# A change to a kernel

A Trainium2 kernel in raw Bass. Each change is traced through the code before it is run; then its result is given, and at the end why.

## The inputs

From the reference program:

~~~python
D_MODEL = 1024
BATCH = 1
SEQ = 256
DEPTH = 1
N_META = 16
POOL_WINDOWS = (2, 4, 8, 16)
N_POOL_GROUPS = 4
POOL_WIDTH = D_MODEL
POOL_GROUP_DIM = POOL_WIDTH // N_POOL_GROUPS
DN_HEADS = 8
DN_HEAD_DIM = 128
DN_WIDTH = DN_HEADS * DN_HEAD_DIM
CONV_WIDTH = 4
CHUNK = 64
N_EXPERT_GROUPS = 4
EXPERTS_PER_GROUP = 8
N_EXPERTS = N_EXPERT_GROUPS * EXPERTS_PER_GROUP
TOP_K_IN_GROUP = 2
D_FF_EXPERT = 512
NORM_EPS = 1e-6
PROJ_SPLITS = [POOL_WIDTH, POOL_WIDTH + 3 * DN_WIDTH, POOL_WIDTH + 4 * DN_WIDTH,
               POOL_WIDTH + 4 * DN_WIDTH + DN_HEADS, POOL_WIDTH + 4 * DN_WIDTH + 2 * DN_HEADS,
               POOL_WIDTH + 4 * DN_WIDTH + 2 * DN_HEADS + D_MODEL]
PROJ_COLS = POOL_WIDTH + 4 * DN_WIDTH + 2 * DN_HEADS + 2 * D_MODEL
kernel_name = "hybrid_pool_gdn_hiermoe_block"
~~~

The reference program's inputs, by name, type and shape:

~~~text
x: float32 [1, 256, 1024]
meta_tokens: float32 [16, 1024]
norm_mix_w: float32 [1, 1024]
w_in: float32 [1, 1024, 7184]
conv_w: float32 [1, 4, 3072]
pool_w: float32 [1, 4, 256, 256]
pool_scale: float32 [1, 1024]
a_log: float32 [1, 8]
dt_bias: float32 [1, 8]
dn_norm_w: float32 [1, 128]
w_out: float32 [1, 1024, 1024]
norm_ffn_w: float32 [1, 1024]
router_group_w: float32 [1, 1024, 4]
router_group_b: float32 [1, 4]
router_expert_w: float32 [1, 1024, 32]
router_expert_b: float32 [1, 32]
expert_w_gate: float32 [1, 4, 8, 1024, 512]
expert_w_up: float32 [1, 4, 8, 1024, 512]
expert_w_down: float32 [1, 4, 8, 512, 1024]
norm_final_w: float32 [1024]
~~~

## The kernel

This version passes the check below. Parts that the changes do not touch are left out, as marked.

~~~python
from contextlib import ExitStack
import numpy as np
import concourse.bass as bass
from concourse import mybir
F32 = mybir.dt.float32
F32R = mybir.dt.float32r
I32 = mybir.dt.int32
U32 = mybir.dt.uint32
ALU = mybir.AluOpType
ACT = mybir.ActivationFunctionType
AX = mybir.AxisListType
P = 128
D = 1024
KT = D // P
META = 16
SEQ = 256
TT = SEQ // P
# ... lines 18 to 29 left out
GROUPS = 4
PER_GROUP = 8
EXPERTS = GROUPS * PER_GROUP
FF = 512
EPS = 1e-6
NEG = -1e30
COL = {"P": 0, "q": 1024, "k": 2048, "v": 3072, "z": 4096, "gA": 5136, "gB": 6160}
COL_AB = 5120
WIN_SLOTS = 3
HI_SLOTS = 3
CHUNK = 4096
SLOTS = 64
PASSES = -(-SEQ // SLOTS)
DESK = 6192
CONSTS = {n: i + 1 for i, n in enumerate(["ones", "ident", "eps", "abz", "masks", "mups", "kqv_zero"])}
RINGS = 3
PAIRS = EXPERTS // 2
QUADS = EXPERTS // 4
PARTS = 4
ROOMS = 2
WIDE = 4 * SLOTS
LOOK = EXPERTS - 8
EARLY = [(1, 0), (1, 1), (1, 2)]
RING_AT = [0, 1, 8, 2, 6, 7, 3, 4, 5]
# ... lines 54 to 60 stand in the diff
ROW_CONV, ROW_MIX, ROW_POOL, ROW_DN, ROWS = 0, 96, 104, 112, 113
FIRST_PIECE = 13
PIECE_STEP = 3
TILE_ORDER = ("v0 P0 k0 q0 k1 q1 v1 P1 gA1 gA0 gB0 z0 P3 k2 q2 k3 v2 P2 z1 q3 "
              "v3 z2 gB1 q4 v4 gB2 gA3 k4 q5 k5 gA2 gB3 z3 v5 z4 P4 gB4 P5 k6 gB5 "
              "q6 v6 z5 z6 gA5 v7 q7 gA4 k7 gB6 P6 gB7 gA6 P7 z7 gA7")
TILES = [(n[:-1], int(n[-1])) for n in TILE_ORDER.split()]
TILE_OF = {t: n for n, t in enumerate(TILES)}
PIECE_AT = {n: (i // 4, i % 4) for i, n in enumerate(range(FIRST_PIECE, FIRST_PIECE + 12 * PIECE_STEP, PIECE_STEP))}
POOL_PARTS = 4
POOL_LO = {0} | {n for n, (t, j) in enumerate(TILES) if t in ("P", "gA") and 5 <= n < len(TILES) - 2}
PERIOD = 39.9
CLOSE = 4
TURN = 3.1
LEVEL = 0.31
TURN_OVER = 0.09
STAY = 5.3
SHIFT = {
    "mixhi": -0.8, "mixlo": -28.5, "round": 7.1, "lo": 1.2, "proj": 1.1, "take": 8.7, "taps": -3.7, "silu": 15.9, "zg": -23.7,
    "window": -12.1, "m": -3.3, "mix": -33.4, "gam": -2.9, "rel": -5.2, "darg": -1.8, "dexp": 8.0, "sq": 4.5, "nn": 7.1,
    "norm": -71.8, "dm": 6.3, "G": 7.7, "KT": 3.0, "VT": 2.8, "ab": -1.4, "base": 8.4, "qkdt": -1.0, "kb": -2.6,
# ... lines 82 to 88 left out
def plan():
# ... lines 90 to 100 left out
    for n, (t, j) in enumerate(TILES):
# ... lines 102 to 267 left out
    def give(key):
# ... lines 269 to 276 left out
    while events:
        now = min(events)[0]
        while events and min(events)[0] <= now + 1e-9:
# ... lines 280 to 284 left out
            elif kind == "done":
                o = ops[k]
                for f in o["frees"]:
                    b = holds.pop(f)
                    left_banks.add(b)
# ... lines 290 to 296 left out
        for e in engines:
# ... lines 298 to 317 left out
            if k[0] == "outk" and k[1] == 0:
                for half in range(2):
                    b = 2 * k[2] + half
# ... lines 321 to 323 left out
            if o["gets"]:
                give(o["gets"])
            if "also" in o:
                give(o["also"])
# ... lines 328 to 335 left out
SEQ_OF, WHERE, USES, _, _, _ = plan()
OT_AT = {step[1:]: n + 1 for n, step in enumerate(s for s in SEQ_OF["pool"] if s[0] == "mask")}
TF_AT = {step[1:]: n + 1 for n, step in enumerate(s for s in SEQ_OF["dve"] if s[0] == "tf")}
MIXHI_AT = {step[1]: n + 1 for n, step in enumerate(s for s in SEQ_OF["act"] if s[0] == "mixhi")}
LO_AT = {}
for _eng, _name in (("dve", "wlo"), ("pool", "wlo_pool")):
    for _i, _s in enumerate(s for s in SEQ_OF[_eng] if s[0] == "lo"):
# ... lines 343 to 345 left out
def build_block(nc, x, meta_tokens, norm_mix_w, w_in, conv_w, pool_w, pool_scale, a_log, dt_bias, dn_norm_w,
# ... lines 347 to 349 left out
    with ctx:
# ... lines 351 to 361 left out
        S = Named()
# ... lines 363 to 366 left out
        rounded = sb("rounded", [P, 2 * HI_SLOTS * D + 2 * KT * L + 2 * KT * 16], F32R)
        room = sb("room", [P, 7 * CHUNK - hall.shape[1] - rounded.shape[1]])
        at = [WIN_SLOTS * D, 0, 0]
        mixer_room = room.shape[1] - CHUNK
        def take(n, rows=P):
# ... lines 372 to 374 left out
        def take_hall(n, rows=P):
# ... lines 376 to 381 left out
        win = room[:, 0:WIN_SLOTS * D].rearrange("p (s k c) -> p s k c", s=WIN_SLOTS, k=KT)
# ... lines 383 to 386 left out
        wlo = take_rounded(HI_SLOTS * D).rearrange("p (s c) -> p s c", s=HI_SLOTS)
        whi = take_rounded(HI_SLOTS * D).rearrange("p (s c) -> p s c", s=HI_SLOTS)
# ... lines 389 to 392 left out
        def chunks(n, rows=CH):
# ... lines 394 to 396 left out
        hn = room[:, at[0]:at[0] + 3 * D].rearrange("p (i d) -> p i d", i=3)
# ... lines 398 to 410 left out
        late = aliased("late", [P, TT * D])
        xlo = sb("xlo", [P, TT, D], F32R)
# ... lines 413 to 418 left out
        give = sb("give", [P, TT * P], F32R)
        desk_at = [0]
        def lay(shape, rows=P):
# ... lines 422 to 441 left out
        poolw = spare[:, 0:D].rearrange("p (g a c) -> p g a c", g=2, a=2)
        merged = aliased("merged", [P, KT, SEQ])
        ysb = aliased("ysb", [P, D])
        ylo = sb("ylo", [P, D], F32R)
        yhi = sb("yhi", [P, D], F32R)
        x0 = aliased("x0", [P, TT, D])
        xhi = sb("xhi", [P, TT, D], F32R)
# ... lines 449 to 451 left out
        wfin = spare[:, 0:D]
# ... lines 453 to 471 left out
        def plane(i, rows=CH, n=24):
            return small[0:rows, i, 0:n]
        def plane3(i, rows=CH):
# ... lines 475 to 479 left out
        pb = [banks[:, i, :] for i in range(8)]
# ... lines 481 to 491 left out
        Gd = spare[0:CH, D:D + LP].rearrange("p (c t) -> p c t", c=NC_)
        xgT = lay_bench([ROOMS, KT, WIDE])
        rt = bench[:, KT * WIDE:KT * WIDE + TT * 18 * 32].rearrange("p (a b c) -> p a b c", a=TT, b=18)
        xres = bench[:, 0:TT * D].rearrange("p (i d) -> p i d", i=TT)
        junk2 = bench[:, KT * WIDE + TT * 18 * 32:KT * WIDE + TT * 18 * 32 + D]
        sgate = lay_bench([FF // 2])
        hmid = lay_bench([2, FF // 4])
        hT = lay_bench([2, P])
        hotw = lay_bench([TT, 2, SLOTS])
        plan = lay_bench([EXPERTS, 2 * TT])
        wslot = lay_bench([2])
        x2T = merged
        kept = merged[:].rearrange("p k t -> p (k t)")
        def turn_bank(n):
            return 4 + n % 3
        routw = spare[:, 0:KT * 36].rearrange("p (k n) -> p k n", k=KT)
        rbias = sb("rbias", [P, 36])
        before, every = give[:, 0:P], give[:, P:2 * P]
        ticks = sb("ticks", [P, TT, EXPERTS], F32R)[:]
        rs = sb("rs", [P, TT, 24])
        ru = sb("ru", [P, TT, 16], U32)
        iota_e = sb("iota_e", [P, EXPERTS])
# ... lines 514 to 520 stand in the diff
        gate_v = expert_w_gate[0].rearrange("g e (p k) f -> (g e) p (k f)", p=P)
        up_v = expert_w_up[0].rearrange("g e (p k) f -> (g e) p (k f)", p=P)
        down_v = expert_w_down[0].rearrange("g e (p j) d -> (g e) p (j d)", p=P)
        def filled(eng, key):
            b, n = WHERE[key]
            eng.wait_ge(full[b], n + 1)
            return pb[b]
        def taken(eng, key):
            b, n = WHERE[key]
            eng.wait_ge(free[b], n + 1)
        def fills(ins, key):
            ins.then_inc(full[WHERE[key][0]], 1)
        def takes(ins, key):
            ins.then_inc(free[WHERE[key][0]], 1)
        def bank(pe, key):
            b, n = WHERE[key]
            if n >= 1:
                pe.wait_ge(free[b], n)
            else:
                pe.wait_ge(S("ulo"), b + 1)
            return pb[b]
# ... lines 542 to 553 left out
        def spread(mask, n=CH):
            return mask.rearrange("p (o t) -> p o t", o=1).to_broadcast([CH, NC_, n])
        def load_chunk(eng, e, c):
            dst = ring[:, RING_AT[3 * (e % RINGS) + c], :]
            src = (gate_v, up_v, down_v)[c][e]
            if e == EXPERTS - 1 and c:
# ... lines 560 to 568 left out
        def overflow(eng, count, one_pass, rest):
            with eng.If(count <= SLOTS):
                rest(False)
            with eng.Else():
                with eng.Fori(1, PASSES) as ps:
                    one_pass(ps)
# ... lines 575 to 577 left out
        def _(sp):
# ... lines 579 to 603 left out
            for step in SEQ_OF["sp"]:
                if step[0] == "land" and WIN_SLOTS <= step[1] < len(TILES):
                    n = step[1]
                    load_tile(n)
                    if n in PIECE_AT:
                        c, part = PIECE_AT[n]
                        rows = slice(32 * part, 32 * part + 32)
# ... lines 611 to 620 left out
                if step[0] == "rout":
                    filled(sp, ("m", HEADS - 1, 1))
                    sp.dma_start(routw[:, :, 0:EXPERTS], router_expert_w[0].rearrange("(p k) n -> p k n", p=P)).then_inc(S("rout_land"), 16)
                    sp.dma_start(routw[:, :, EXPERTS:36], router_group_w[0].rearrange("(p k) n -> p k n", p=P)).then_inc(S("rout_land"), 16)
                    sp.dma_start(rbias[:, 0:EXPERTS], router_expert_b[0:1, :].to_broadcast([P, EXPERTS])).then_inc(S("rout_land"), 16)
                    sp.dma_start(rbias[:, EXPERTS:36], router_group_b[0:1, :].to_broadcast([P, GROUPS])).then_inc(S("rout_land"), 16)
# ... lines 627 to 632 left out
            def one_pass(ps):
                base = EXPERTS * ps
                again = not isinstance(ps, int)
                for e in range(EXPERTS):
                    if e == RINGS and not again:
                        sp.wait_ge(S("logits"), TT)
                        sp.dma_start(wfin, norm_final_w[None, :].to_broadcast([P, D])).then_inc(S("wf_land"), 16)
                    for c, used in enumerate(("gate", "up", "y")):
                        if e >= RINGS:
                            sp.wait_ge(S(used), base + (e - RINGS + 1))
                        elif again:
                            sp.wait_ge(S(used), base)
                        if again or (e and (e, c) not in EARLY):
# ... lines 646 to 648 left out
            with sp.If(count > SLOTS):
                with sp.Fori(1, PASSES) as ps:
                    one_pass(ps)
# ... lines 652 to 657 left out
        def _(act):
# ... lines 659 to 664 left out
            junk = merged[:].rearrange("p k t -> p (k t)")[:, 0:D]
            for n, i in enumerate((2, 0, 1)):
# ... lines 667 to 674 left out
            def round_tile(n):
                if n >= len(TILES) + HI_SLOTS:
                    act.wait_ge(S("wout_used"), n - len(TILES) - HI_SLOTS + 1)
                elif n >= HI_SLOTS:
                    filled(act, ("proj", n - HI_SLOTS))
                act.wait_ge(win_land[n % WIN_SLOTS], 16 * (n // WIN_SLOTS + 1))
                nc.scalar.activation(whi[:, n % HI_SLOTS], win[:, n % WIN_SLOTS].rearrange("p k c -> p (k c)"), ACT.Copy).then_inc(S("whi"), 1)
            def take_tile(n, t, j):
                p = filled(act, ("proj", n))
                if t in "kqv":
# ... lines 685 to 689 left out
                    nc.scalar.activation(acc[:, i, FROM[t]:L], p[:, 0:L - FROM[t]], ACT.Copy, scale=w3).then_inc(S("tap3"), 1)
                elif t == "z":
# ... lines 692 to 694 left out
                elif t == "gB":
# ... lines 696 to 698 left out
                elif t == "gA":
# ... lines 700 to 702 left out
                else:
                    if j >= 2:
                        act.wait_ge(S("pooled"), j // 2 * 2)
                    takes(nc.scalar.activation(pt[:, j % 2, :], p[:, 0:L], ACT.Copy), ("proj", n))
            def copy(dst, key, n, rows=CH, **kw):
                p = filled(act, key)
                takes(nc.scalar.activation(dst, p[0:rows, 0:NC_ * n].rearrange("p (c t) -> p c t", c=NC_), ACT.Copy, **kw), key)
            for step in SEQ_OF["act"]:
                kind = step[0]
                if kind == "uhi":
# ... lines 713 to 716 left out
                    nc.scalar.activation(uhi[:, k, :], pb[k][:, 0:L], ACT.Copy, scale=prmT[:, ROW_MIX + k:ROW_MIX + k + 1]).then_inc(S("uhi"), 1)
# ... lines 718 to 720 left out
                if kind == "abT":
                    p = filled(act, ("abp",))
                    act.wait_ge(S("consts"), CONSTS["abz"])
                    takes(nc.scalar.activation(abT[:, PAD:LP], p[0:16, 0:L], ACT.Copy), ("abp",))
# ... lines 725 to 744 left out
                if kind == "mixhi":
                    k = step[1]
                    act.wait_ge(S("mixed"), k + 1)
                    nc.scalar.activation(mhi[:, k * SEQ:(k + 1) * SEQ], merged[:, k, :], ACT.Copy).then_inc(S("mixhi"), 1)
# ... lines 749 to 773 left out
                if kind == "ac":
# ... lines 775 to 779 left out
                    for r in range(3):
                        rows = slice(32 * r, 32 * r + 32)
                        nc.scalar.activation(Ac[rows, h % 2], Ab[rows, h % 2, :, rows], ACT.Copy).then_inc(S("ac"), 1)
                if kind == "wb":
# ... lines 784 to 786 left out
                    elif h >= 2:
# ... lines 788 to 790 left out
                    takes(nc.scalar.activation((Wd if lv == 5 else Wc)[0:n, h % 2], p[0:n, 0:CH].rearrange("p (c t) -> p c t", c=NC_), ACT.Copy), ("W", h, lv))
# ... lines 792 to 802 left out
                if kind == "o1e":
# ... lines 804 to 807 left out
                    takes(nc.scalar.activation(o1s[:, c - 1, :], p[0:CH, 0:P], ACT.Copy,
# ... lines 809 to 828 left out
            def cast(n):
                k, i = n % KT, n // KT
                act.wait_ge(S("turned"), KT + n + 1)
                nc.scalar.activation(x2T[:, k, i * P:(i + 1) * P], pb[turn_bank(n)][:, 0:P], ACT.Copy, scale=gain[:, k:k + 1]).then_inc(S("uT"), 1)
# ... lines 833 to 850 left out
            for i in range(TT):
                act.wait_ge(S("rinv"), i + 1)
                nc.scalar.activation(xhi[:, i, :], xn[:, i, :], ACT.Copy, scale=rs[:, i, 1:2]).then_inc(S("xhi"), 1)
            act.wait_ge(S("logits"), TT)
            nc.scalar.activation(kept[:, D:2 * D], xres[:, 1, :], ACT.Copy).then_inc(S("kept"), 1)
            warm(ACT.Exp, 1)
            act.wait_ge(S("kept"), 1)
            for part in (0, 2):
                act.wait_ge(S("gathered"), part + 1)
                for k in (2 * part, 2 * part + 1):
                    nc.scalar.activation(xgT[:, 0, k, :], pb[FIRST_BANK[part]][:, (k - 2 * part) * WIDE:(k - 2 * part + 1) * WIDE], ACT.Copy,
# ... lines 862 to 866 left out
                nc.scalar.activation(rs[:, i, 4:5], rs[:, i, 5:6], ACT.Exp).then_inc(S("rexp"), 1)
            def one_pass(ps):
                base = EXPERTS * ps
                again = not isinstance(ps, int)
                for e in range(EXPERTS):
                    n = e + base
                    pair, g = e // 2, e % 2
                    first = e == 0 and not again
                    act.wait_ge(S("gate"), n + 1)
                    if not first:
                        act.wait_ge(S("hmid"), n)
                    nc.scalar.activation(sgate[:], pb[5][:, 0:FF // 2], ACT.Silu).then_inc(S("sgate"), 1)
                    act.wait_ge(S("hTp"), n + 1)
                    if not first:
                        act.wait_ge(S("y"), n)
                    nc.scalar.activation(hT.rearrange("p a b -> p (a b)"), pb[5][:, FF // 2:FF], ACT.Copy).then_inc(S("hT"), 1)
                    last = e == EXPERTS - 1
                    if last and not again:
                        warm(ACT.Sqrt, 3)
                    act.wait_ge(S("y"), n + 1)
                    if g == 0 and not first:
# ... lines 888 to 899 stand in the diff
                    if e == LOOK and not again:
                        counted.append(fullest(act))
            def finish(over):
                junk3 = bench[:, ROOMS * KT * WIDE:ROOMS * KT * WIDE + 512]
                def square(i, half):
                    n = 2 * i + half
                    act.wait_ge(S("experts_done") if over else S("closed"), 1 if over else n + 1)
                    if n:
                        act.wait_ge(S("ms_last"), n)
                    nc.scalar.activation(junk3, pb[n][:], ACT.Square, scale=1.0 / 32.0, accum_out=rs[:, i, 12 + half:13 + half]).then_inc(S("ms_last"), 1)
                def root(i):
                    act.wait_ge(S("ms_sum"), i + 1)
                    nc.scalar.activation(rs[:, i, 15:16], rs[:, i, 14:15], ACT.Sqrt, bias=eps[:]).then_inc(S("rms_last"), 1)
                square(0, 0)
                square(0, 1)
                square(1, 0)
                root(0)
                square(1, 1)
                root(1)
                act.wait_ge(S("inv_last"), 2)
                act.wait_ge(S("gained"), 3)
                nc.scalar.activation(xn[:, 1, 0:512], xn[:, 1, 0:512], ACT.Copy, scale=rs[:, 1, 21:22]).then_inc(S("final_side"), 1)
# ... lines 922 to 927 left out
        def _(pool):
# ... lines 929 to 944 left out
            chain(nc.gpsimd.affine_select(out=negs[:, 0, :], in_=negs[:, 0, :], compare_op=ALU.is_gt, fill=NEG, base=0,
# ... lines 946 to 954 left out
            for lv, b in enumerate(LEVELS[:MASKED]):
# ... lines 956 to 962 left out
            def low_tile(n):
                pool.wait_ge(S("whi"), n + 1)
                w = win[:, n % WIN_SLOTS].rearrange("p k c -> p (k c)")
                for part in range(POOL_PARTS):
                    cols = slice(part * D // POOL_PARTS, (part + 1) * D // POOL_PARTS)
                    ins = nc.gpsimd.tensor_tensor(wlo[:, lo_slot(n), cols], w[:, cols], whi[:, n % HI_SLOTS, cols].bitcast(F32), ALU.subtract)
                ins.then_inc(S("wlo_pool"), 1)
            for r in range(3):
# ... lines 971 to 976 left out
                rows = slice(32 * r, 32 * r + 32)
# ... lines 978 to 992 left out
            def window(j):
# ... lines 994 to 999 left out
                for s in range(g + 1):
# ... lines 1001 to 1004 left out
                    nc.gpsimd.tensor_tensor(dst[:, lo:L], a[:, lo:L], a[:, lo - w:L - w], ALU.add).then_inc(S("win_chain"), 1)
# ... lines 1006 to 1014 left out
            for step in SEQ_OF["pool"]:
# ... lines 1016 to 1020 left out
                if kind == "darg":
# ... lines 1022 to 1025 left out
                    nc.gpsimd.tensor_tensor(Dm[:, h % 2], spread(negs[:, 0, :]), rel[:], ALU.subtract).then_inc(S("darg"), 1)
                    if h >= KQV:
                        filled(pool, ("os", h - KQV, 2))
                    nc.gpsimd.tensor_tensor(DT[:, h % KQV], spread(negs[:, 1, :]), rel[:], ALU.add).then_inc(S("darg"), 1)
# ... lines 1030 to 1035 left out
                if kind == "mask":
# ... lines 1037 to 1042 left out
                    elif h >= 2:
                        filled(pool, ("W", h - 2, lv + 2))
                    mask_blocks(h, lv)
            chain(nc.gpsimd.iota(iota_e[:], pattern=[[1, EXPERTS]], base=0, channel_multiplier=0, allow_small_or_imprecise_dtypes=True))
            chain(nc.gpsimd.iota(iota_g[:], pattern=[[1, GROUPS], [0, PER_GROUP]], base=0, channel_multiplier=0, allow_small_or_imprecise_dtypes=True))
            chain(nc.gpsimd.iota(iota_c[:], pattern=[[1, SLOTS]], base=1, channel_multiplier=0, allow_small_or_imprecise_dtypes=True))
# ... lines 1049 to 1055 left out
        def _(dve):
# ... lines 1057 to 1063 left out
            for n, i in enumerate((2, 0, 1)):
# ... lines 1065 to 1068 left out
                for half in range(2):
                    cols = slice(half * 512, half * 512 + 512)
# ... lines 1071 to 1084 left out
            for step in SEQ_OF["dve"]:
# ... lines 1086 to 1091 left out
                if kind == "xa":
                    p = filled(dve, ("abt",))
                    dve.wait_ge(S("bias_land"), 2 * 16)
                    V.tensor_tensor(plane3(X_), p[0:CH, 0:48].rearrange("p (c n) -> p c n", c=3)[:, :, 0:8], bc8[:, 1:2, :].to_broadcast([CH, 3, 8]),
                                    ALU.add).then_inc(S("xa"), 1)
                    dve.wait_ge(S("xa"), 1)
                if kind == "beta":
                    taken(dve, ("abt",))
                    chain(V.tensor_scalar(plane(BETA_), plane(EB_), 1.0, None, ALU.add))
                    chain(V.reciprocal(plane(BETA_), plane(BETA_)))
                    chain(V.tensor_scalar(plane(NBETA_), plane(BETA_), -1.0, None, ALU.mult))
                if kind == "g":
                    chain(V.tensor_scalar(plane(RL_), plane(X_), 0.0, None, ALU.max))
                    dve.wait_ge(S("lnp"), 1)
                    chain(V.tensor_tensor(plane(SP_), plane(RL_), plane(LN_), ALU.add))
# ... lines 1107 to 1117 left out
                if kind == "taps":
# ... lines 1119 to 1125 left out
                    for tap in (2, 1, 0):
                        sh = 3 - tap
                        f = FROM[t]
                        ins = V.scalar_tensor_tensor(acc[:, i, f + sh:L], p[:, 0:L - f - sh], prmT[:, tap * 24 + col:tap * 24 + col + 1],
                                                     acc[:, i, f + sh:L], ALU.mult, ALU.add)
# ... lines 1131 to 1136 left out
                if kind == "zg":
# ... lines 1138 to 1140 left out
                    V.scalar_tensor_tensor(zs[:, j % 2, :], thB[:, :], 1.0, zs[:, j % 2, :], ALU.add, ALU.mult).then_inc(S("zg"), 1)
                if kind == "norm":
# ... lines 1143 to 1146 left out
                    takes(V.tensor_scalar(sums[:, NC_:2 * NC_], p[0:CH, 0:NC_], EPS, None, ALU.add), ("nn", h))
                    g = filled(dve, ("G", h))
                    chain(V.tensor_tensor(Gd, c3(g[0:CH, 0:LP]), ident[0:CH, 0:CH].rearrange("p (o t) -> p o t", o=1).to_broadcast([CH, NC_, CH]), ALU.mult))
                    chain(V.tensor_reduce(sums[:, 0:NC_], Gd, AX.X, ALU.add))
                    chain(V.tensor_scalar(sums[:, 0:NC_], sums[:, 0:NC_], EPS, None, ALU.add))
# ... lines 1152 to 1176 left out
                if kind == "base":
# ... lines 1178 to 1184 left out
                    chain(V.tensor_tensor(Tc[:, h % 2], Tmp[:, 0], unit.rearrange("p (o t) -> p o t", o=1).to_broadcast([CH, NC_, 32]), ALU.add))
# ... lines 1186 to 1212 left out
                if kind == "uc":
                    h, lv = step[1:]
                    p = filled(dve, ("YT", h, lv))
                    if lv < 3:
                        takes(V.tensor_tensor(Uc[:, h % 2], c3(p[0:CH, 0:CH]), Uc[:, h % 2], ALU.add), ("YT", h, lv))
                    elif lv == 3:
                        if h >= 2:
                            filled(dve, ("wT", h - 2))
                        for r in range(3):
                            rows = slice(32 * r, 32 * r + 32)
                            ins = V.tensor_tensor(Uf[rows, h % 2, :, rows], c3(p[rows, 0:CH]), Uc[rows, h % 2], ALU.add)
# ... lines 1224 to 1227 left out
                if kind == "tf":
# ... lines 1229 to 1232 left out
                    elif lv == 3:
                        if h >= 2:
                            filled(dve, ("YT", h - 2, 5))
                        for r in range(2):
                            rows = slice(32 * r, 32 * r + 32)
# ... lines 1238 to 1241 left out
                if kind == "so":
# ... lines 1243 to 1252 left out
                    else:
                        taken(dve, ("o1", h, c))
                        ins = V.tensor_tensor(osb[:, c, :], p[0:CH, 0:P], o1s[:, c - 1, :], ALU.add)
                        if c == 1:
# ... lines 1257 to 1259 left out
                            takes(V.scalar_tensor_tensor(St[:, 1, :], St[:, 0, :], small[:, CD_, c * 8 + h:c * 8 + h + 1],
                                                         p[:, P:2 * P], ALU.mult, ALU.add), key)
                        else:
                            takes(ins, key)
                if kind == "vn":
# ... lines 1265 to 1268 left out
                    takes(V.scalar_tensor_tensor(vn[:, c - 1, :], p[0:CH, 0:P], -1.0, ub[:, h % 2, c, :], ALU.mult, ALU.add), ("ws", h, c))
# ... lines 1270 to 1279 left out
                if kind == "mix0":
# ... lines 1281 to 1284 left out
                    takes(V.scalar_tensor_tensor(thA[:, d, :], thA[:, d, :], 1.0, p[:, 0:SEQ], ALU.add, ALU.mult), ("m", j, d))
# ... lines 1286 to 1289 left out
                if kind == "mix":
# ... lines 1291 to 1294 left out
                    V.scalar_tensor_tensor(merged[:, ch, :], thA[:, d, :], halfs[:, ch:ch + 1], merged[:, ch, :], ALU.mult, ALU.add).then_inc(S("mixed"), 1)
            for i in range(TT):
                dve.wait_ge(S(f"xres_land{i}"), 16)
                for half in range(2):
                    dve.wait_ge(S("outproj"), i * (1 + half) + 1)
                    V.tensor_tensor(turned(i)[:, 64 * half:64 * half + 64, :], pb[2 * i + half].rearrange("p (q k) -> p q k", k=KT),
                                    xres[:, i, half * 512:(half + 1) * 512].rearrange("p (q k) -> p q k", k=KT), ALU.add).then_inc(S("summed"), 1)
# ... lines 1302 to 1320 left out
            def pick(i):
# ... lines 1322 to 1324 left out
                V.scalar_tensor_tensor(rt[:, i, 0:2, :].rearrange("p a c -> p (a c)")[:, 0:36], pb[7][:, 0:36],
                                       rs[:, i, 1:2], rbias[:], ALU.mult, ALU.add).then_inc(S("logits_read"), 1)
# ... lines 1327 to 1329 left out
                chain(V.tensor_tensor(row(3), iota_g[:], ru[:, i, 0:1].to_broadcast([P, EXPERTS]), ALU.not_equal))
                chain(V.scalar_tensor_tensor(row(4), row(3), NEG, row(0), ALU.mult, ALU.add))
                chain(V.max(row(5)[:, 0:8], row(4)))
                chain(V.max_index(ru[:, i, 8:16], row(5)[:, 0:8], row(4)))
                for k in range(2):
                    counts["dve_chain"] += 1
                    V.tensor_tensor(row(6 + k), iota_e[:], ru[:, i, 8 + k:9 + k].to_broadcast([P, EXPERTS]), ALU.is_equal).then_inc(S("dve_chain"), 1)
                dve.wait_ge(S("dve_chain"), counts["dve_chain"])
                V.tensor_tensor(ticks[:, i, :], row(6), row(7), ALU.add).then_inc(S("picked"), 1)
                dve.wait_ge(S("picked"), i + 1)
            def first_slots(i):
                dve.wait_ge(S("pos"), i + 1)
                V.tensor_tensor(plan[:, :, i], pb[4 + 2 * i][:, 64 * i:64 * i + EXPERTS], ticks[:, i, :].bitcast(F32), ALU.mult).then_inc(S("plan"), 1)
                dve.wait_ge(S("plan"), i + 1)
                V.tensor_tensor(hot[:, i, :].rearrange("p (g s) -> p g s", g=4), iota_c[:].rearrange("p (o s) -> p o s", o=1).to_broadcast([P, 4, SLOTS]),
                                plan[:, 0:4, i:i + 1].to_broadcast([P, 4, SLOTS]), ALU.is_equal).then_inc(S("hot"), 1)
# ... lines 1346 to 1353 left out
            for cols in (slice(0, 3 * D // PARTS), slice(3 * D // PARTS, D)):
# ... lines 1355 to 1360 left out
            def weighed():
                dve.wait_ge(S("rexp"), 2 * TT)
                both(lambda i: V.reciprocal(rs[:, i, 6:7], rs[:, i, 3:4]))
                both(lambda i: V.tensor_scalar(rs[:, i, 7:8], rs[:, i, 4:5], 1.0, None, ALU.add))
# ... lines 1365 to 1368 left out
                both(lambda i: V.scalar_tensor_tensor(plan[:, :, TT + i], rt[:, i, 7, :], rs[:, i, 20:21], rt[:, i, 10, :], ALU.mult, ALU.add))
            def settle():
                dve.wait_ge(S("total"), 1)
                chain(V.max(most[:], pb[7][:, 0:EXPERTS]))
                V.tensor_copy(mosti[:], most[:, 0:1]).then_inc(S("most"), 1)
            def one_pass(ps):
                again = not isinstance(ps, int)
                experts, pairs, parts = EXPERTS * ps, PAIRS * ps, QUADS * PARTS * ps
                def slots_of(q):
                    dve.wait_ge(S("gathered"), parts + q * PARTS)
                    for t in range(TT):
                        ins = V.tensor_tensor(hot[:, t, :].rearrange("p (g s) -> p g s", g=4),
                                              iota_c[:].rearrange("p (o s) -> p o s", o=1).to_broadcast([P, 4, SLOTS]),
                                              plan[:, 4 * q:4 * q + 4, t:t + 1].to_broadcast([P, 4, SLOTS]), ALU.is_equal)
                    ins.then_inc(S("hot"), 1)
                def bring(q, part):
                    n = q * PARTS + part
                    dve.wait_ge(S("gathered"), parts + (n + 1))
                    if part == 0 and (again or q >= ROOMS):
                        dve.wait_ge(S("up"), experts + (4 * q - 4))
                    per = KT // PARTS
                    gains = gain[:, per * part:per * (part + 1)].rearrange("p (k o) -> p k o", o=1)
                    V.tensor_tensor(xgT[:, q % ROOMS, per * part:per * (part + 1), :],
                                    pb[FIRST_BANK[part] if q == 0 and not again else 4][:].rearrange("p (k s) -> p k s", k=per),
                                    gains.to_broadcast([P, per, WIDE]), ALU.mult).then_inc(S("xgT"), 1)
                def lower(i):
                    for half in range(2):
                        cols = slice(half * 512, (half + 1) * 512)
# ... lines 1397 to 1402 stand in the diff
                    dve.wait_ge(S("fewer"), TT * ps)
                if again:
                    slots_of(0)
                    for part in range(PARTS):
                        bring(0, part)
                else:
                    dve.wait_ge(S("kept"), 1)
                    bring(0, 1)
                    bring(0, 3)
                    weigh()
                    weighed()
                    settle()
                for e in range(EXPERTS):
                    q, j, i, g = e // 4, e % 4, e // 2, e % 2
                    if g == 0 and i:
# ... lines 1418 to 1423 stand in the diff
                        dve.wait_ge(S("hTp"), experts + e)
# ... lines 1425 to 1454 stand in the diff
                    cols = slice(half * 512, (half + 1) * 512)
                    dve.wait_ge(S("ms_last"), 2 * i + half + 1)
                    V.tensor_tensor(xn[:, i, cols], pb[2 * i + half][:], wfin[:, cols], ALU.mult).then_inc(S("gained"), 1)
                def total(i):
                    dve.wait_ge(S("ms_last"), 2 * i + 2)
                    V.tensor_tensor(rs[:, i, 14:15], rs[:, i, 12:13], rs[:, i, 13:14], ALU.add).then_inc(S("ms_sum"), 1)
                def inverse(i):
                    dve.wait_ge(S("rms_last"), i + 1)
                    V.reciprocal(rs[:, i, 21:22], rs[:, i, 15:16]).then_inc(S("inv_last"), 1)
                    dve.wait_ge(S("inv_last"), i + 1)
                gained(0, 0)
                gained(0, 1)
                total(0)
                gained(1, 0)
                inverse(0)
                total(1)
                dve.wait_ge(S("gained"), 2)
                V.tensor_scalar(xn[:, 0, :], xn[:, 0, :], rs[:, 0, 21:22], None, ALU.mult).then_inc(S("final"), 1)
                gained(1, 1)
                inverse(1)
# ... lines 1475 to 1481 left out
        def _(pe):
# ... lines 1483 to 1504 left out
            def parts(o, hi, lo, k, lo_at):
                for n, (a, b) in enumerate(((hi, uhi), (hi, ulo), (lo, uhi))):
# ... lines 1507 to 1536 left out
            def per_block(key, product):
                p = bank(pe, key)
                for c in range(NC_):
                    for r in range(3):
                        rows = slice(32 * r, 32 * r + 32)
                        ins = product(p[rows, c * 32:(c + 1) * 32], c, rows)
                fills(ins, key)
            for step in SEQ_OF["pe"]:
# ... lines 1545 to 1602 left out
                if kind == "W":
# ... lines 1604 to 1610 left out
                    if lv < MASKED:
                        per_block(("W", h, lv), lambda o, c, rows: T.matmul(o, Ob[rows, h % 2, lv % 2, c, :], Uc[rows, h % 2, c, :], start=True, stop=True, skip_group_check=True))
                    else:
                        b = LEVELS[lv]
                        low, diag = slice(0, b), slice(b, b + 32)
                        per_chunk(("W", h, lv), b, 32, lambda o, c: T.matmul(o, Ab[diag, h % 2, c, low], Uf[diag, h % 2, c, diag], start=True, stop=True, skip_group_check=True))
                if kind == "YT":
# ... lines 1618 to 1623 left out
                    if lv < MASKED:
                        per_block(("YT", h, lv), lambda o, c, rows: T.matmul(o, Tc[rows, h % 2, c, :], Wc[rows, h % 2, c, :], start=True, stop=True, skip_group_check=True))
                    else:
                        b = LEVELS[lv]
                        low, made = slice(0, b), Wd if lv == 5 else Wc
                        per_chunk(("YT", h, lv), b, 32, lambda o, c: T.matmul(o, Th[low, h % 2, c, low], made[low, h % 2, c, :], start=True, stop=True, skip_group_check=True))
# ... lines 1630 to 1674 left out
                if kind == "outk":
# ... lines 1676 to 1681 left out
                    for kk, half in which:
                        if kk == 0:
                            bank(pe, ("out", 2 * i + half))
                        n = len(TILES) + kk
                        whole, low = mhi[:, kk * SEQ:(kk + 1) * SEQ], mixed_low(kk)
                        for a, w, first, last in ((whole, whi[:, n % HI_SLOTS], True, False), (whole, wlo[:, lo_slot(n)], False, False), (low, whi[:, n % HI_SLOTS], False, True)):
                            ins = T.matmul(pb[2 * i + half], a[:, i * P:(i + 1) * P], w[:, half * 512:(half + 1) * 512],
                                           start=(kk == 0 and first), stop=(kk == KT - 1 and last), skip_group_check=True)
# ... lines 1690 to 1701 left out
            def logit(n):
# ... lines 1703 to 1705 left out
                ins = T.matmul(pb[7][:, 0:36], x2T[:, k, i * P:(i + 1) * P], routw[:, k, :], start=(k == 0), stop=(k == KT - 1),
                               skip_group_check=True)
# ... lines 1708 to 1720 left out
            def place(i):
                pe.wait_ge(S("picked"), i + 1)
                where = pb[4 + 2 * i][:, 64 * i:64 * i + EXPERTS]
# ... lines 1724 to 1726 left out
            def count_all():
                T.matmul(pb[7][:, 0:EXPERTS], every, ticks[:, 0, :], start=True, stop=False)
                T.matmul(pb[7][:, 0:EXPERTS], every, ticks[:, 1, :], start=False, stop=True).then_inc(S("total"), 1)
            def seed(n):
# ... lines 1731 to 1735 left out
                T.matmul(pb[n], ident[:], x, start=False, stop=True, skip_group_check=True)
# ... lines 1737 to 1740 left out
            def one_pass(ps):
                again = not isinstance(ps, int)
                experts, pairs, parts = EXPERTS * ps, PAIRS * ps, QUADS * PARTS * ps
                def gather(q, part, k):
                    n = q * PARTS + part
                    per = KT // PARTS
                    if k == 0:
                        pe.wait_ge(S("hot"), QUADS * ps + q + 2)
                        pe.wait_ge(S("xgT"), parts + n - 2)
# ... lines 1750 to 1757 left out
                def gather_first():
                    per = KT // PARTS
                    def products(x, part, t):
                        for k in range(per):
                            ch = (part * per + k) * P
                            ins = T.matmul(pb[FIRST_BANK[part]][:, k * WIDE:(k + 1) * WIDE], x[:, t, ch:ch + P], hot[:, t, :],
                                           start=(k == 0 and t == 0 and x is xhi), stop=(t == TT - 1 and x is xlo), skip_group_check=True)
# ... lines 1765 to 1776 left out
                    for t in range(TT):
                        products(xhi, PARTS - 1, t)
                    for t in range(TT):
                        pe.wait_ge(S("xlo"), TT + t + 1)
                        ins = products(xlo, PARTS - 1, t)
                    ins.then_inc(S("gathered"), 1)
                def landed(e, c):
                    short = c and e % RINGS == (EXPERTS - 1) % RINGS
                    if e == 0 and not again:
                        pe.wait_ge(S(f"first_land{c}"), 4 * 16)
                        return
                    loads = ps * (uses(EXPERTS, e % RINGS, RINGS) - short) - (e % RINGS == 0)
                    pe.wait_ge(S(f"w_land{3 * (e % RINGS) + c}"), 16 * (loads + (e // RINGS + 1)))
                def gate_up(e, c, name):
                    q, j, i, g = e // 4, e % 4, e // 2, e % 2
                    first = e == 0 and not again
                    if not first and c == 0:
                        pe.wait_ge(S("xgT"), parts + PARTS * (q + 1) - 2)
                    if not (c == 1 and e == EXPERTS - 1):
                        landed(e, c)
                    if not first:
# ... lines 1798 to 1805 stand in the diff
                            pe.wait_ge(S("xgT_side"), kt // 4 * 2 + 2)
                        if first and c == 0 and kt % 4 == 2:
                            pe.wait_ge(S("xgT"), kt // 4 + 1)
                        if c == 1 and e == EXPERTS - 1 and kt % (KT // 2) == 0:
                            pe.wait_ge(S(f"last_up_land{kt // (KT // 2)}"), 16 * ps + 16)
                        for half in range(2):
                            ins = T.matmul(pb[5 + c][half * 64:half * 64 + SLOTS, 0:256], xgT[:, q % ROOMS, kt, j * SLOTS:(j + 1) * SLOTS],
# ... lines 1813 to 1819 stand in the diff
                            for y in (yhi, ylo):
# ... lines 1821 to 1835 stand in the diff
                    pe.wait_ge(S("hmid"), experts + (e + 1))
# ... lines 1837 to 1844 stand in the diff
                def down(e):
                    pe.wait_ge(S("hT"), experts + (e + 1))
                    if e == 0 and not again:
# ... lines 1848 to 1855 stand in the diff
                    for j in range(4):
                        if e == EXPERTS - 1:
                            pe.wait_ge(S(f"last_down_land{j}"), 16 * ps + 16)
                        for half in range(2):
                            ins = T.matmul(pb[7][half * 64:half * 64 + SLOTS, :], hT[:, j % 2, j // 2 * SLOTS:(j // 2 + 1) * SLOTS], w[:, j, half * 512:(half + 1) * 512],
                                           start=(j == 0), stop=(j == 3), skip_group_check=True)
                    ins.then_inc(S("y"), 1)
                if again:
                    for part in range(PARTS):
                        for k in range(KT // PARTS):
                            gather(0, part, k)
                else:
                    gather_first()
                for e in range(EXPERTS):
                    q, j, i, g = e // 4, e % 4, e // 2, e % 2
# ... lines 1871 to 1891 stand in the diff
                if over:
                    pe.sem_inc(S("experts_done"), 1)
            counted = []
            one_pass(0)
            overflow(pe, counted[0], one_pass, finish)
_INS = ["x", "meta_tokens", "norm_mix_w", "w_in", "conv_w", "pool_w", "pool_scale", "a_log", "dt_bias", "dn_norm_w",
        "w_out", "norm_ffn_w", "router_group_w", "router_group_b", "router_expert_w", "router_expert_b",
        "expert_w_gate", "expert_w_up", "expert_w_down", "norm_final_w"]
_OUTS = [((1, SEQ, D), "float32")]
def kernel(**inputs):
    import numpy as _np
    import concourse.bacc as _bacc
    from concourse import mybir as _mybir
    from concourse.bass_utils import run_bass_kernel_spmd as _run
    nc = _bacc.Bacc("TRN2", target_bir_lowering=False, num_devices=1)
    arrays, args = {}, []
    for name in _INS:
        a = _np.ascontiguousarray(inputs[name])
        arrays[f"in_{name}_dram"] = a
        args.append(nc.dram_tensor(f"in_{name}_dram", a.shape, _mybir.dt.from_np(a.dtype), kind="ExternalInput").ap())
    for i, (shape, dtype) in enumerate(_OUTS):
# ... lines 1913 to 1918 left out
~~~

## The check

Each version is built for the chip and then run in the instruction-level simulator with its race detector on. The run must end, and the outputs must be finite and agree with the reference within bounds. A version can fail by a data race, a semaphore race, a deadlock, NaN or inf, wrong values, a read of memory that it has not written, or a refusal by the build. The simulator fills memory that was never written with NaN and refuses most reads of bytes that still belong to an earlier tile.

## Change 1, to the kernel above

~~~diff
--- before.py
+++ after.py
@@ -54,7 +54,9 @@
 CAST_ACT = [0, 1, 2, 3, 4, 10, 11, 12, 13, 14, 15]
 SEEDS_AT = {0: [2], 1: [3]}
 FIRST_BANK = [5, 4, 7, 6]
-YS = 2 * EXPERTS - 1
+YS = 2 * EXPERTS - 2
+GIVES = PAIRS + 1
+ALONE = (EXPERTS - 2, EXPERTS - 1)
 WARM = 16
 BRIDGE = 4
 KQV = 4
@@ -514,7 +516,8 @@
         iota_g = sb("iota_g", [P, EXPERTS])
         iota_c = sb("iota_c", [P, SLOTS])
         below = sb("below", [P, P])
-        share = xgT[:, 0, 0, :]
+        shares = xgT[:, 0, 0, :], xgT[:, 0, 1, :]
+        yalone = ysb[:, 0:512], ysb[:, 512:D]
         most = sb("most", [P, 8])
         mosti = sb("mosti", [P, 1], I32)
         w_in_v = w_in[0].rearrange("(k p) n -> p k n", p=P)
@@ -888,12 +891,15 @@
                         act.wait_ge(S("given"), 2 * (pair + (PAIRS - 1) * ps))
                         if again and pair == 0:
                             act.wait_ge(S("closed"), 4 * ps)
-                    for half in range(1 if last else 2):
-                        nc.scalar.activation(ysb[g * SLOTS:(g + 1) * SLOTS, half * 512:(half + 1) * 512],
-                                             pb[7][half * 64:half * 64 + SLOTS, :], ACT.Copy).then_inc(S("ysb"), 1)
+                    if e in ALONE:
+                        nc.scalar.activation(yalone[g], pb[7], ACT.Copy).then_inc(S("ysb"), 1)
+                    else:
+                        for half in range(2):
+                            nc.scalar.activation(ysb[g * SLOTS:(g + 1) * SLOTS, half * 512:(half + 1) * 512],
+                                                 pb[7][half * 64:half * 64 + SLOTS, :], ACT.Copy).then_inc(S("ysb"), 1)
                     if g == 1 and not last:
                         act.wait_ge(S("ysb"), YS * ps + 2 * e + 2)
-                        act.wait_ge(S("give"), PAIRS * ps + (pair + 1))
+                        act.wait_ge(S("give"), GIVES * ps + (pair + 1))
                         for half in range(2):
                             nc.scalar.activation(yhi[:, half * 512:(half + 1) * 512], ysb[:, half * 512:(half + 1) * 512],
                                                  ACT.Copy, scale=wslot[:, 0:1]).then_inc(S("yhi"), 1)
@@ -1397,6 +1403,13 @@
                         dve.wait_ge(S("yhi"), 2 * (PAIRS - 1) * ps + (2 * i + half + 1))
                         V.scalar_tensor_tensor(ylo[:, cols], ysb[:, cols], wslot[:, 0:1], yhi[:, cols].bitcast(F32),
                                                ALU.mult, ALU.subtract).then_inc(S("ylo"), 1)
+                def weights(a, b, turned_before):
+                    if again or a:
+                        dve.wait_ge(S("givep"), turned_before)
+                    for t in range(TT):
+                        for f, e in enumerate((a, b)):
+                            ins = V.tensor_scalar(hotw[:, t, f, :], iota_c[:], plan[:, e, t:t + 1], plan[:, e, TT + t:TT + t + 1], ALU.is_equal, ALU.mult)
+                    ins.then_inc(S("hotw"), 1)
                 if again:
                     for i in range(TT):
                         V.tensor_scalar(plan[:, :, i], plan[:, :, i], -float(SLOTS), None, ALU.add).then_inc(S("fewer"), 1)
@@ -1418,6 +1431,8 @@
                         lower(i - 1)
                     if j == 0 and q + 1 < QUADS:
                         slots_of(q + 1)
+                    if e == EXPERTS - 1:
+                        weights(e, e, GIVES * ps + PAIRS)
                     dve.wait_ge(S("sgate"), experts + (e + 1))
                     dve.wait_ge(S("up"), experts + (e + 1))
                     if again or e:
@@ -1425,30 +1440,23 @@
                     V.tensor_tensor(hmid[:], pb[6][:, 0:FF // 2].rearrange("s (p j) -> s j p", j=2),
                                     sgate[:].rearrange("s (p j) -> s j p", j=2), ALU.mult).then_inc(S("hmid"), 1)
                     if g == 0:
-                        if again or i:
-                            dve.wait_ge(S("givep"), pairs + i)
-                        for t in range(TT):
-                            for f in range(2):
-                                ins = V.tensor_scalar(hotw[:, t, f, :], iota_c[:], plan[:, e + f, t:t + 1], plan[:, e + f, TT + t:TT + t + 1], ALU.is_equal, ALU.mult)
-                        ins.then_inc(S("hotw"), 1)
+                        weights(e, e if e in ALONE else e + 1, GIVES * ps + i)
                     if q + 1 < QUADS:
                         bring(q + 1, j)
-                    if g == 1:
-                        dve.wait_ge(S("givep"), pairs + (i + 1))
+                    if e in ALONE:
+                        dve.wait_ge(S("givep"), GIVES * ps + PAIRS + g)
+                        V.tensor_copy(shares[g], pb[6][:, FF // 2:FF // 2 + TT * P]).then_inc(S("give"), 1)
+                    elif g == 1:
+                        dve.wait_ge(S("givep"), GIVES * ps + (i + 1))
                         if again or i:
                             dve.wait_ge(S("given"), 2 * (PAIRS - 1) * ps + 2 * i)
                         if again and i == 0:
                             dve.wait_ge(S("closed"), 4 * ps)
-                        if i < PAIRS - 1:
-                            V.tensor_reduce(wslot[:, 0:1], pb[6][:, FF // 2:FF // 2 + TT * P], AX.X, ALU.add).then_inc(S("wslot"), 1)
-                            V.tensor_scalar(give[:], pb[6][:, FF // 2:FF // 2 + TT * P], 0.0, None, ALU.is_gt).then_inc(S("give"), 1)
-                            dve.wait_ge(S("wslot"), (PAIRS - 1) * ps + (i + 1))
-                        else:
-                            V.tensor_copy(share, pb[6][:, FF // 2:FF // 2 + TT * P]).then_inc(S("give"), 1)
+                        V.tensor_reduce(wslot[:, 0:1], pb[6][:, FF // 2:FF // 2 + TT * P], AX.X, ALU.add).then_inc(S("wslot"), 1)
+                        V.tensor_scalar(give[:], pb[6][:, FF // 2:FF // 2 + TT * P], 0.0, None, ALU.is_gt).then_inc(S("give"), 1)
+                        dve.wait_ge(S("wslot"), (PAIRS - 1) * ps + (i + 1))
                     if e == LOOK and not again:
                         counted.append(fullest(dve))
-                dve.wait_ge(S("y"), experts + EXPERTS)
-                V.tensor_copy(ysb[SLOTS:2 * SLOTS, 512:1024], pb[7][SLOTS:2 * SLOTS, :]).then_inc(S("ysb_side"), 1)
             def finish(over):
                 dve.wait_ge(S("wf_land"), 16)
                 def gained(i, half):
@@ -1798,8 +1806,8 @@
                         pe.wait_ge(S("hmid"), experts + e)
                         if c == 0:
                             pe.wait_ge(S("hT"), experts + e)
-                        elif g == 0:
-                            pe.wait_ge(S("give"), pairs + i)
+                        elif g == 0 or e in ALONE:
+                            pe.wait_ge(S("give"), GIVES * ps + i + (e == EXPERTS - 1))
                     w = ring[:, RING_AT[3 * (e % RINGS) + c], :].rearrange("p (k q h j) -> p k h q j", k=KT, h=2, j=2)
                     for kt in range(KT):
                         if first and c == 0 and kt % 4 == 0:
@@ -1813,7 +1821,7 @@
                                            w[:, kt, half], start=(kt == 0), stop=(kt == KT - 1), skip_group_check=True)
                     ins.then_inc(S(name), 1)
                 def spread(i):
-                    pe.wait_ge(S("give"), pairs + (i + 1))
+                    pe.wait_ge(S("give"), GIVES * ps + (i + 1))
                     for half in range(2):
                         pe.wait_ge(S("ylo"), 2 * (PAIRS - 1) * ps + (2 * i + half + 1))
                         for t in range(TT):
@@ -1821,15 +1829,14 @@
                                 ins = T.matmul(pb[2 * t + half], give[:, t * P:(t + 1) * P], y[:, half * 512:(half + 1) * 512],
                                                start=False, stop=True, skip_group_check=True)
                         ins.then_inc(S("given"), 1)
-                def spread_last():
-                    pe.wait_ge(S("give"), pairs + PAIRS)
-                    pe.wait_ge(S("ysb"), YS * (ps + 1))
-                    for t in range(TT):
-                        for half in range(2):
-                            if half == 1:
-                                pe.wait_ge(S("ysb_side"), 1 * ps + 1)
-                            ins = T.matmul(pb[2 * t + half], share[:, t * P:(t + 1) * P], ysb[:, half * 512:(half + 1) * 512],
-                                           start=False, stop=True, skip_group_check=True)
+                def spread_alone(g, t):
+                    pe.wait_ge(S("give"), GIVES * ps + PAIRS + g)
+                    pe.wait_ge(S("ysb"), YS * (ps + 1) - 1 + g)
+                    for half in range(2):
+                        rows = slice(half * SLOTS, (half + 1) * SLOTS)
+                        ins = T.matmul(pb[2 * t + half], shares[g][rows, t * P:(t + 1) * P], yalone[g][rows],
+                                       start=False, stop=True, skip_group_check=True)
+                        if g:
                             ins.then_inc(S("closed"), 1)
                 def turn_mid(e):
                     i, g = e // 2, e % 2
@@ -1837,8 +1844,8 @@
                     for b in range(2):
                         ins = T.transpose(pb[5][:, FF // 2 + b * P:FF // 2 + (b + 1) * P], hmid[:, b, :], ident[:])
                     ins.then_inc(S("hTp"), 1)
-                    if g == 1:
-                        pe.wait_ge(S("hotw"), pairs + (i + 1))
+                    if g == 1 or e in ALONE:
+                        pe.wait_ge(S("hotw"), GIVES * ps + i + 1 + (e == EXPERTS - 1))
                         for t in range(TT):
                             ins = T.transpose(pb[6][:, FF // 2 + t * P:FF // 2 + (t + 1) * P], hotw[:, t].rearrange("p g s -> p (g s)"), ident[:])
                         ins.then_inc(S("givep"), 1)
@@ -1848,8 +1855,6 @@
                         pe.wait_ge(S("most"), 1)
                     if again or e:
                         pe.wait_ge(S("ysb"), YS * ps + 2 * e)
-                    if again and e == 0:
-                        pe.wait_ge(S("ysb_side"), 1 * ps)
                     if e < EXPERTS - 1:
                         landed(e, 2)
                     w = ring[:, RING_AT[3 * (e % RINGS) + 2], :].rearrange("p (j d) -> p j d", j=4)
@@ -1871,21 +1876,26 @@
                     gate_up(e, 0, "gate")
                     if e == 0 and not again:
                         count_all()
-                    if g == 0 and i:
-                        spread(i - 1)
                     gate_up(e, 1, "up")
                     if not again:
                         for n in SEEDS_AT.get(e, ()):
                             seed(n)
                     if q + 1 < QUADS:
                         gather(q + 1, j, 0)
+                    if e == EXPERTS - 1:
+                        spread_alone(0, 0)
                     turn_mid(e)
+                    if e == EXPERTS - 1:
+                        spread_alone(0, 1)
                     if q + 1 < QUADS:
                         gather(q + 1, j, 1)
+                    if g == 0 and i:
+                        spread(i - 1)
                     down(e)
                     if e == LOOK and not again:
                         counted.append(fullest(pe))
-                spread_last()
+                for t in range(TT):
+                    spread_alone(1, t)
                 if again:
                     pe.wait_ge(S("closed"), 4 * ps + 4)
             def finish(over):
~~~

### Trace

1. The diff, in order.
- Constants: `YS` goes from 63 to 62. `GIVES = PAIRS + 1` = 17 and `ALONE` = (30, 31) are new.
- Buffers: `share` becomes `shares`, two 256-column planes of room 0 of `xgT`. `yalone` is the two 512-column halves of `ysb`.
- ACT: for e in `ALONE`, one full-height copy of `pb[7]` with one `ysb` increment, otherwise two. The `give` wait is rescaled to 17 per pass.
- DVE: new `weights(a, b, turned_before)` fills `hotw`. It is called after hmid for even e and once more early in e = 31. Experts 30 and 31 copy `pb[6]` columns 256:512 into `shares[g]`. The `ysb_side` copy is removed.
- PE `gate_up`: the `give` wait is also used for e = 31.
- PE `spread`: rescaled, and called after `turn_mid` and the gathers.
- PE `spread_last` becomes `spread_alone(g, t)` with K = 64 row halves into banks `2*t + half`.
- PE `turn_mid`: a `hotw` wait and `givep` increment also at e = 30.
- PE `down`: the `ysb_side` wait is removed; `pe.wait_ge(S("ysb"), YS * ps + 2 * e)` stays.

2. Layout of the lone experts. `down` puts output columns 0:512 on partitions 0:64 of `pb[7]` and 512:1024 on 64:128. The ACT copy to `yalone[g]` keeps that. `weights(e, e)` repeats expert e in both f slots, so the transposed `hotw` holds the same slot weights on rows 0:64 and 64:128. `shares[g][rows]` against `yalone[g][rows]` into `pb[2*t + half]` is therefore the right product, [64,128] by [64,512], one bank each. Halves 0 and 1 use different row tiles, and the Trainium skill's PSUM page forbids different row tiles in one bank at once. Half 0 always goes to banks 0 and 2, half 1 to banks 1 and 3. The layout holds.

3. Do the shares overwrite live `xgT` data? Experts 28 to 31 have q = 7 and read room 1. Room 0 was last read by `gate_up(27)`. DVE at e = 30 has waited `up` >= 31 before writing `shares[0]`. In a later pass, `bring(0, part)` waits for `gathered` from matmuls issued after `spread_alone`, and matmuls complete in program order according to the TensorE page. No overlap.

4. `give`, `givep` and `hotw`, pass 0.
- Pairs 0 to 14 give 15 of each, then e = 30 makes 16 and e = 31 makes 17.
- DVE e = 30: `weights(30, 30, 15)` makes `hotw` 16. PE `turn_mid(30)` waits 15 + 1 = 16 and makes `givep` 16. DVE waits 16 + 0 and makes `give` 16.
- PE `gate_up(31, 1)` waits 0 + 15 + 1 = 16. This is met, and it protects the upper half of `pb[6]` before the next transposes.
- DVE e = 31: `weights` waits `givep` >= 16 and makes `hotw` 17; `turn_mid(31)` waits 17. These three counts agree.

5. Moved `spread(i - 1)`. At e = 2 it waits `give` 1 and `ylo` 1 then 2. DVE runs `lower(0)` at the top of e = 2, before it waits for `up`, so both arrive. ACT waits `given` >= 2 only after `y` >= 3, and `spread(0)` stands before `down(2)`. At e = 30, `spread(14)` takes `given` to 30, and ACT's wait is 2*15 = 30. DVE at e = 29 waits `given` >= 28, met by `spread(13)` at e = 28. No cycle arises from the move.

6. `ysb` increments, pass 0. ACT runs `for half in range(2)` for e = 0..29, giving 60. Expert 30 adds one, so 61; expert 31 adds one, so 62. The pass total matches `YS`. `spread_alone(0, t)` waits `YS*(ps+1) - 1 + 0` = 61, met after expert 30's copy. `spread_alone(1, t)` waits 62.

7. Does the wait left in `down` still match? The line is `if again or e: pe.wait_ge(S("ysb"), YS * ps + 2 * e)`.
- e = 1 waits 2, and expert 0 gave 2.
- e = 16 waits 32, and experts 0..15 gave 32.
- e = 30 waits 60, and experts 0..29 gave 60.
- e = 31 waits 62, but the experts before it gave only 61.

8. Who can supply the 62nd increment? Only ACT at e = 31, through `nc.scalar.activation(yalone[g], pb[7], ACT.Copy).then_inc(S("ysb"), 1)`. Ahead of it on the ACT queue is `act.wait_ge(S("y"), n + 1)` with n = 31, so `y` >= 32. `y` stands at 31 after `down(30)`, and its 32nd increment is `ins.then_inc(S("y"), 1)` at the end of `down(31)`. PE is stopped at that function's head waiting for `ysb` >= 62. PE waits for ACT and ACT waits for PE.

9. Could a left-out line add one more `ysb`? The old pass total was 31*2 + 1 = 63 = old `YS`, exactly what `spread_last` waited for. The new 61 wait in `spread_alone(0, t)` also counts from zero. DVE's removed copy used `ysb_side`, not `ysb`. The printed counts leave no spare increment.

10. Is anything met earlier? `ysb` columns 0:512 are overwritten by expert 30 after `given` >= 30, hence after `ylo` 30 and the reads by `lower(14)`. Columns 512:1024 follow later in ACT order. `hotw` is rewritten only after `givep` 16. `spread_alone(0, 0)` and `(0, 1)` have both of their waits satisfied before `down(31)`. Nothing found fails before expert 31.

11. Weighing. The circular wait sits in pass 0 and does not depend on data or schedule: `down(31)` needs 62 `ysb` increments when only 61 can exist before its own result. The overflow pass is never reached. The forecast is a hang at the last expert's down projection.

Verdict before the run: it deadlocks (chance of passing: 3 in 100).

### Result

The version deadlocked.

~~~text
DeadlockException: Deadlock detected!
simulate(): machine quiescent with 11 timeline(s) still parked — deadlock:
  Core 0: ACT waits for PE, PE waits for ACT.
  The program has branches, so an instruction said to be still to come may never run.
  Core 0: ACT is stuck at I-2067 (Activation, kernel.py:895): s_y (Sem149) is 31 and must be >= 32. PE I-11212 (Matmult, kernel.py:1865) would add 1, but comes 8 instructions after I-11201, where PE is stuck; 32 more instructions would add to it.
  Core 0: PE is stuck at I-11201 (EventSemaphore, just before kernel.py:1865): s_ysb (Sem207) is 61 and must be >= 62. ACT I-2067 (Activation, kernel.py:895) would add 1, but ACT is stuck at it; 62 more instructions would add to it.
  Core 0: SP is stuck at I-681 (DMACopy, kernel.py:656): s_final (Sem158) is 0 and must be >= 1. DVE I-4945 (TensorScalarPtr, kernel.py:1480) would add 1, but comes 7 instructions after I-4932, where DVE is stuck; 3 more instructions would add to it.
  Core 0: DVE is stuck at I-4932 (TensorTensor, 
~~~

## Trying a fix

Steps 7 and 8 found it: PE holds `s_ysb` at 61 needing 62 in `down(31)`, while ACT holds `s_y` at 31 needing 32. A repair can lower only the last expert's wait by one, since expert 30 now adds one increment.

~~~diff
--- before.py
+++ after.py
@@ -1855,5 +1855,5 @@
                         pe.wait_ge(S("most"), 1)
                     if again or e:
-                        pe.wait_ge(S("ysb"), YS * ps + 2 * e)
+                        pe.wait_ge(S("ysb"), YS * ps + 2 * e - (e == EXPERTS - 1))
                     if e < EXPERTS - 1:
                         landed(e, 2)
~~~

`down(31)` now waits for 61, which expert 30's copy of `pb[7]` supplies, so the bank is free before it is rewritten. The 62nd increment follows on ACT after the counted ones. Expert 0 of a later pass still waits for 62 per pass. The remaining risk is a race or a wrong value in `spread_alone` that the deadlock hid; the counts of `give`, `givep`, `hotw` and `closed` agree as recounted. Chance of passing: 88 in 100.

The patched version passed the check.

The pass confirms that 61 is the right count for `down(31)` in pass 0 and that no second fault was hidden behind it there; whether the overflow pass ran is not shown, and the patched version was not run on a chip. The patch cures the fault: `pb[7]` is still protected until expert 30's copy has been made. It adds no order and gives up no part of the change.

## Why change 1 failed

Before the change expert 30 still gave two `ysb` increments, so twice the expert number was right at every wait in `down`. Expert 31 alone gave one, and the only wait of its pass behind that one was on the total. The rule comes from the code and the message: a wait never ends when the increment that it lacks can come only from work that itself depends on that wait being passed. A chip would hang too (not run); the Trainium skill's page on debugging hangs lists unsatisfiable semaphore waits as a cause.

The trace in hindsight. The forecast before the first run was right. Steps 7 and 8 decided it and hold.

Step 3 is loose only in its part on a later pass: that part rests on the order of `gathered`, whose lines are partly left out. Step 9 closed the doubt about left-out increments by the old total, and the count in the message confirms it. The counts for `give`, `givep` and `hotw` in step 4 hold on recount for pass 0, and the patched version passes with those lines unchanged. Whether that run entered the overflow pass is not shown.

To carry over. When a change alters how many increments one loop trip gives, recount every wait on that semaphore whose count takes in that trip, in the same trip or a later one, including waits whose line the diff leaves as context, and not just the total per pass.
